# Start-up of the first FFN: token transposes by token group, gain and lambda transposes, PE warm-up and an early ACT instruction

A Trainium2 kernel in raw Bass, reviewed for correctness before it was run.

## The reference

~~~python
import math
import jax
import jax.numpy as jnp
from jax import lax
import numpy as np
D_MODEL = 2048
BATCH = 1
SEQ = 256
DEPTH = 1
DEC_BATCH = 1
DEC_SEQ = 64
PAST_LEN = 512
CHUNK = 64
Q_BLOCK = 128
EPS = 1e-6
NEG_INF = -1e30
D_FF = 5632
DA_HEADS = 8
DA_HALF = 64
DA_HEAD_DIM = 2 * DA_HALF
DA_WIDTH = DA_HEADS * DA_HEAD_DIM
MLA_HEADS = 8
Q_LORA = 512
KV_LORA = 256
QK_NOPE = 128
QK_ROPE = 64
QK_HEAD = QK_NOPE + QK_ROPE
V_HEAD = 128
MLA_WIDTH = MLA_HEADS * V_HEAD
MIX_WIDTH = DA_WIDTH + MLA_WIDTH
IN_COLS = 3 * DA_WIDTH + Q_LORA + KV_LORA + QK_ROPE
ROPE_THETA = 10000.0
kernel_name = "hymba_diffattn_mla_macaron_stream"
def _rmsnorm(x, g):
    xf = x.astype(jnp.float32)
    y = xf * lax.rsqrt(jnp.mean(xf * xf, axis=-1, keepdims=True) + EPS)
    return (y * g.astype(jnp.float32)).astype(x.dtype)
def _swiglu(x, w_gate, w_up, w_down):
    return (jax.nn.silu(x @ w_gate) * (x @ w_up)) @ w_down
def _alibi_slopes(n):
    return jnp.asarray(np.array([2.0 ** (-8.0 * (i + 1) / n) for i in range(n)], np.float32))
def _rope(x, pos):
    half = x.shape[-1] // 2
    inv = ROPE_THETA ** (-jnp.arange(half, dtype=jnp.float32) / half)
    ang = pos.astype(jnp.float32)[:, None] * inv[None, :]
    cos = jnp.cos(ang)[:, None, :]
    sin = jnp.sin(ang)[:, None, :]
    xf = x.astype(jnp.float32)
    x1, x2 = xf[..., :half], xf[..., half:]
    return jnp.concatenate([x1 * cos - x2 * sin, x1 * sin + x2 * cos], axis=-1).astype(x.dtype)
def _chunk_mask(qpos, kpos):
    return (kpos[None, :] // CHUNK) <= (qpos[:, None] // CHUNK)
def _diff_attn_core(q, qpos, k, v, kpos, lam, slopes):
    mask = _chunk_mask(qpos, kpos)
    dist = jnp.abs(qpos[:, None] - kpos[None, :]).astype(jnp.float32)
    bias = -slopes[:, None, None] * dist[None]
    scale = DA_HALF ** -0.5
    def probs(qa, ka):
        s = jnp.einsum("bqhd,bkhd->bhqk", qa, ka, preferred_element_type=jnp.float32) * scale + bias
        return jax.nn.softmax(jnp.where(mask, s, NEG_INF), axis=-1)
    a = probs(q[..., :DA_HALF], k[..., :DA_HALF]) - lam * probs(q[..., DA_HALF:], k[..., DA_HALF:])
    return jnp.einsum("bhqk,bkhd->bqhd", a.astype(v.dtype), v)
def _mla_core(q, qpos, k, v, kpos):
    mask = _chunk_mask(qpos, kpos)
    s = jnp.einsum("bqhd,bkhd->bhqk", q, k, preferred_element_type=jnp.float32) * (QK_HEAD ** -0.5)
    p = jax.nn.softmax(jnp.where(mask, s, NEG_INF), axis=-1)
    return jnp.einsum("bhqk,bkhd->bqhd", p.astype(v.dtype), v)
def _attend(fn, q, qpos, blocked):
    if not blocked:
        return fn(q, qpos)
    B, T = q.shape[0], q.shape[1]
    nb = T // Q_BLOCK
    qb = jnp.moveaxis(q.reshape((B, nb, Q_BLOCK) + q.shape[2:]), 1, 0)
    pb = qpos.reshape(nb, Q_BLOCK)
    out = lax.map(lambda a: fn(a[0], a[1]), (qb, pb))
    return jnp.moveaxis(out, 0, 1).reshape((B, T) + out.shape[3:])
def _token_mix(h, qpos, past, w_in, lq1, lk1, lq2, lk2, da_subln, q_norm, w_uq,
               kv_norm, w_ukv, w_out, layer_idx, blocked):
    B, T, _ = h.shape
    z = h @ w_in
    o1, o2, o3 = DA_WIDTH, 2 * DA_WIDTH, 3 * DA_WIDTH
    o4, o5 = o3 + Q_LORA, o3 + Q_LORA + KV_LORA
    da_q = z[..., :o1].reshape(B, T, DA_HEADS, DA_HEAD_DIM)
    da_k = z[..., o1:o2].reshape(B, T, DA_HEADS, DA_HEAD_DIM)
    da_v = z[..., o2:o3].reshape(B, T, DA_HEADS, DA_HEAD_DIM)
    c_q = z[..., o3:o4]
    c_kv = _rmsnorm(z[..., o4:o5], kv_norm)
    k_r = _rope(z[..., o5:][:, :, None, :], qpos)[:, :, 0, :]
    q_m = (_rmsnorm(c_q, q_norm) @ w_uq).reshape(B, T, MLA_HEADS, QK_HEAD)
    q_m = jnp.concatenate([q_m[..., :QK_NOPE], _rope(q_m[..., QK_NOPE:], qpos)], axis=-1)
    if past is None:
        k_all, v_all, ckv_all, kr_all = da_k, da_v, c_kv, k_r
        kpos = qpos
    else:
        ck, cv, cckv, ckr = past
        k_all = jnp.concatenate([ck, da_k], axis=1)
        v_all = jnp.concatenate([cv, da_v], axis=1)
        ckv_all = jnp.concatenate([cckv, c_kv], axis=1)
        kr_all = jnp.concatenate([ckr, k_r], axis=1)
        kpos = jnp.arange(ck.shape[1] + T, dtype=jnp.int32)
    Tk = k_all.shape[1]
    lam_init = 0.8 - 0.6 * math.exp(-0.3 * layer_idx)
    lam = (jnp.exp(jnp.sum(lq1.astype(jnp.float32) * lk1.astype(jnp.float32)))
           - jnp.exp(jnp.sum(lq2.astype(jnp.float32) * lk2.astype(jnp.float32))) + lam_init)
    slopes = _alibi_slopes(DA_HEADS)
    out_da = _attend(lambda qb, pb: _diff_attn_core(qb, pb, k_all, v_all, kpos, lam, slopes),
                     da_q, qpos, blocked)
    out_da = _rmsnorm(out_da, da_subln) * (1.0 - lam_init)
    kv = (ckv_all @ w_ukv).reshape(B, Tk, MLA_HEADS, QK_NOPE + V_HEAD)
    k_m = jnp.concatenate(
        [kv[..., :QK_NOPE], jnp.broadcast_to(kr_all[:, :, None, :], (B, Tk, MLA_HEADS, QK_ROPE))], axis=-1)
    v_m = kv[..., QK_NOPE:]
    out_mla = _attend(lambda qb, pb: _mla_core(qb, pb, k_m, v_m, kpos), q_m, qpos, blocked)
    merged = jnp.concatenate([out_da.reshape(B, T, DA_WIDTH), out_mla.reshape(B, T, MLA_WIDTH)], axis=-1)
    return merged @ w_out, (da_k, da_v, c_kv, k_r)
def _trunk(x, qpos, caches, w, blocked):
    (ffn1_norm, ffn1_w_gate, ffn1_w_up, ffn1_w_down, mix_norm, w_in,
     lq1, lk1, lq2, lk2, da_subln, q_norm, w_uq, kv_norm, w_ukv, w_out,
     ffn2_norm, ffn2_w_gate, ffn2_w_up, ffn2_w_down, final_norm) = w
    states = []
    for l in range(DEPTH):
        x = x + 0.5 * _swiglu(_rmsnorm(x, ffn1_norm[l]), ffn1_w_gate[l], ffn1_w_up[l], ffn1_w_down[l])
        past = None if caches is None else (caches[0][l], caches[1][l], caches[2][l], caches[3][l])
        y, st = _token_mix(_rmsnorm(x, mix_norm[l]), qpos, past, w_in[l], lq1[l], lk1[l], lq2[l], lk2[l],
                           da_subln[l], q_norm[l], w_uq[l], kv_norm[l], w_ukv[l], w_out[l], l, blocked)
        x = x + y
        x = x + 0.5 * _swiglu(_rmsnorm(x, ffn2_norm[l]), ffn2_w_gate[l], ffn2_w_up[l], ffn2_w_down[l])
        states.append(st)
    y = _rmsnorm(x, final_norm)
    new_state = tuple(jnp.stack([s[i] for s in states], axis=0) for i in range(4))
    return y, new_state
def setup_inputs(seed: int = 0) -> dict:
    key = jax.random.key(seed)
    ks = jax.random.split(key, 32)
    f32 = jnp.float32
    L = DEPTH
    def nrm(k, shape, scale=1.0):
        return jax.random.normal(k, shape, f32) * scale
    def gain(k, n):
        return 1.0 + 0.05 * nrm(k, (L, n))
    return {
        "x_prompt": nrm(ks[0], (BATCH, SEQ, D_MODEL)),
        "x_sample": nrm(ks[1], (DEC_BATCH, DEC_SEQ, D_MODEL)),
        "cache_da_k": nrm(ks[2], (L, DEC_BATCH, PAST_LEN, DA_HEADS, DA_HEAD_DIM)),
        "cache_da_v": nrm(ks[3], (L, DEC_BATCH, PAST_LEN, DA_HEADS, DA_HEAD_DIM)),
        "cache_mla_ckv": nrm(ks[4], (L, DEC_BATCH, PAST_LEN, KV_LORA)),
        "cache_mla_krope": nrm(ks[5], (L, DEC_BATCH, PAST_LEN, QK_ROPE)),
        "ffn1_norm": gain(ks[6], D_MODEL),
        "ffn1_w_gate": nrm(ks[7], (L, D_MODEL, D_FF), D_MODEL ** -0.5),
        "ffn1_w_up": nrm(ks[8], (L, D_MODEL, D_FF), D_MODEL ** -0.5),
        "ffn1_w_down": nrm(ks[9], (L, D_FF, D_MODEL), D_FF ** -0.5),
        "mix_norm": gain(ks[10], D_MODEL),
        "w_in": nrm(ks[11], (L, D_MODEL, IN_COLS), D_MODEL ** -0.5),
        "da_lambda_q1": nrm(ks[12], (L, DA_HALF), 0.1),
        "da_lambda_k1": nrm(ks[13], (L, DA_HALF), 0.1),
        "da_lambda_q2": nrm(ks[14], (L, DA_HALF), 0.1),
        "da_lambda_k2": nrm(ks[15], (L, DA_HALF), 0.1),
        "da_subln": gain(ks[16], DA_HEAD_DIM),
        "mla_q_norm": gain(ks[17], Q_LORA),
        "mla_w_uq": nrm(ks[18], (L, Q_LORA, MLA_HEADS * QK_HEAD), Q_LORA ** -0.5),
        "mla_kv_norm": gain(ks[19], KV_LORA),
        "mla_w_ukv": nrm(ks[20], (L, KV_LORA, MLA_HEADS * (QK_NOPE + V_HEAD)), KV_LORA ** -0.5),
        "w_out": nrm(ks[21], (L, MIX_WIDTH, D_MODEL), MIX_WIDTH ** -0.5),
        "ffn2_norm": gain(ks[22], D_MODEL),
        "ffn2_w_gate": nrm(ks[23], (L, D_MODEL, D_FF), D_MODEL ** -0.5),
        "ffn2_w_up": nrm(ks[24], (L, D_MODEL, D_FF), D_MODEL ** -0.5),
        "ffn2_w_down": nrm(ks[25], (L, D_FF, D_MODEL), D_FF ** -0.5),
        "final_norm": 1.0 + 0.05 * nrm(ks[26], (D_MODEL,)),
    }
def reference(x_prompt, x_sample, cache_da_k, cache_da_v, cache_mla_ckv, cache_mla_krope,
              ffn1_norm, ffn1_w_gate, ffn1_w_up, ffn1_w_down, mix_norm, w_in,
              da_lambda_q1, da_lambda_k1, da_lambda_q2, da_lambda_k2, da_subln,
              mla_q_norm, mla_w_uq, mla_kv_norm, mla_w_ukv, w_out,
              ffn2_norm, ffn2_w_gate, ffn2_w_up, ffn2_w_down, final_norm):
    w = (ffn1_norm, ffn1_w_gate, ffn1_w_up, ffn1_w_down, mix_norm, w_in,
         da_lambda_q1, da_lambda_k1, da_lambda_q2, da_lambda_k2, da_subln,
         mla_q_norm, mla_w_uq, mla_kv_norm, mla_w_ukv, w_out,
         ffn2_norm, ffn2_w_gate, ffn2_w_up, ffn2_w_down, final_norm)
    pos_p = jnp.arange(x_prompt.shape[1], dtype=jnp.int32)
    y_prompt, st_p = _trunk(x_prompt, pos_p, None, w, True)
    past_len = cache_da_k.shape[2]
    pos_s = past_len + jnp.arange(x_sample.shape[1], dtype=jnp.int32)
    y_sample, st_s = _trunk(x_sample, pos_s,
                            (cache_da_k, cache_da_v, cache_mla_ckv, cache_mla_krope), w, False)
    new_da_k_p, new_da_v_p, new_ckv_p, new_kr_p = st_p
    new_da_k_s, new_da_v_s, new_ckv_s, new_kr_s = st_s
    return (y_prompt, y_sample, new_da_k_p, new_da_v_p, new_ckv_p, new_kr_p,
            new_da_k_s, new_da_v_s, new_ckv_s, new_kr_s)
_drawn_inputs = setup_inputs
def setup_inputs(seed=0):
    import zlib
    import numpy as np
    out = dict(_drawn_inputs(seed))
    spreads = {}
    factors = {'cache_mla_krope': 2.711, 'da_lambda_q2': 8.0, 'mla_q_norm': 8.0, 'ffn2_norm': 3.25}
    for name, (base, spread) in spreads.items():
        noise = np.random.default_rng([zlib.crc32(name.encode()), seed]).standard_normal(out[name].shape)
        drawn = base * np.exp(spread * noise) if base else spread * noise
        out[name] = jnp.asarray(drawn.astype(out[name].dtype))
    for name, factor in factors.items():
        out[name] = (out[name] * factor).astype(out[name].dtype)
    return out
~~~

## The kernel before

This version passed the check below.

Parts that the change does not touch are left out, as marked.

~~~python
from contextlib import ExitStack
import numpy as np
import concourse.bass as bass
from concourse import mybir
F32 = mybir.dt.float32
F32R = mybir.dt.float32r
ALU = mybir.AluOpType
ACT = mybir.ActivationFunctionType
AX_X = mybir.AxisListType.X
P = 128
D = 2048
KT = D // P
SEQ = 256
DEC = 64
T = SEQ + DEC
PAST = 512
CHUNK = 64
KEYS = PAST + DEC
F = 5632
UC = 512
UK = 4
PARTS = F // UC
HEADS = 8
DH = 128
HALF = 64
QL = 512
KVL = 256
ROPE = 64
QKH = DH + ROPE
ROPE_THETA = 10000.0
EPS = 1e-6
LAM_INIT = 0.2
JOB_CC, JOB_CTOK, JOB_KV = 20, 23, 26
DA_SCALE = HALF ** -0.5
MLA_SCALE = QKH ** -0.5
NEG = -1e30
BIG = 1e30
SLOPES = [2.0 ** (-8.0 * (i + 1) / HEADS) for i in range(HEADS)]
HB = 4
RAW_SLOTS = 4
SPLIT_SLOTS = 2
TOK = [(0, P), (P, P), (SEQ, DEC)]
NTOK = T + PAST
Y_JOBS = [(j, t, r0, rows) for j in range(4) for t, (r0, rows) in enumerate(TOK)]
C_ID, C_STACK, C_SWAP = 0, 128, 192
C_COS, C_SIN, C_DIST, C_DISTS, C_ALL = 320, 640, 960, 1344, 1920
G_F1, G_MIX, G_F2, G_FIN, G_SUB, G_Q, G_KV, G_ALL = 0, 16, 32, 48, 64, 65, 69, 71
FFN_UNITS, FFN_GROUPS = 12 * PARTS, 6 * PARTS
U_Z = FFN_UNITS
U_OA = U_Z + 32
U_UQ = U_OA + 4
U_OA2 = U_UQ + 3
U_UKV = (U_OA2 + 2, U_OA2 + 4)
U_OA3 = (U_OA2 + 3, U_OA2 + 5)
U_OB = U_OA2 + 6
U_F2 = U_OB + 8
U_END = U_F2 + FFN_UNITS
GR_Z = FFN_GROUPS
GR_OA = GR_Z + 8
GR_UQ = GR_OA + 2
GR_ROPE = GR_UQ + 3
GR_OA2 = GR_ROPE + 1
GR_OA3 = GR_OA2 + 1
GR_OB = GR_OA3 + 1
GR_F2 = GR_OB + 8
H_STEPS = PARTS - 1 + 4
Z_COLS = [0, 1024, 2048, 512, 1536, 2560, 3072, 3584]
Z_WIDTH = [UC] * 7 + [KVL + ROPE]
Z_TILE = [3, 0, 1, 2]
W_ALL = 15488
X_TOK, S_ROWS, S_LROWS = 0, 11904, 12032
F_GS, F_H, F_SQ, F_ACC, F_V, F_T = 6144, 7424, 8704, 9984, 11264, 11584
# ... lines 73 to 75 left out
M_QN, M_QR, M_KN, M_VM, M_KR, M_P, M_AT, M_DG = 0, 2560, 3840, 7168, 10752, 11584, 12928, 14336
M_CQ, M_CKV, M_KRAW, M_SQ, M_V, M_Y, M_T, M_CTOK = 0, 3840, 4480, 4800, 6080, 6400, 6720, 9472
M_QRD = 14976
M_SQ2, M_CCT, M_CCKV, M_CKR, M_RT = 7168, 8192, 11584, 12608, 13120
PW = 1344
PH = SEQ + P
SEGS = [(0, SEQ), (PH, SEQ), (SEQ, P), (PH + SEQ, P), (2 * PH, KEYS)]
KV_COLS = [(0, 0, KVL + ROPE), (KVL + ROPE, KVL, ROPE)]
Y_TOK = 0
def build(nc, x_prompt, x_sample, cache_k, cache_v, cache_ckv, cache_kr,
# ... lines 86 to 91 left out
    with ctx:
        def sb(name, shape, dt):
            return ctx.enter_context(nc.sbuf_tensor(name, shape, dt))
        def sem(name):
            return ctx.enter_context(nc.semaphore(name))
        xT = sb("xT", [P, KT, T], F32)
        mov_hi = sb("mov_hi", [P, KT, T], F32R)
        mov_lo = sb("mov_lo", [P, KT, T], F32R)
        raw = sb("raw", [P, RAW_SLOTS, UK * UC], F32)
        w_hi = sb("w_hi", [P, SPLIT_SLOTS, UK * UC], F32R)
        w_lo = sb("w_lo", [P, SPLIT_SLOTS, UK * UC], F32R)
        h_hi = sb("h_hi", [P, 2 * NTOK], F32R)
        h_lo = sb("h_lo", [P, 2 * NTOK], F32R)
        work = sb("work", [P, W_ALL], F32)
        tab = sb("tab", [P, C_ALL], F32)
        ones = sb("ones", [P, P], F32)
        gains = sb("gains", [P, G_ALL], F32)
        rstd = sb("rstd", [P, T], F32)
        lamin = sb("lamin", [HALF, 6], F32)
        lam = sb("lam", [P, 10], F32)
        tok = sb("tok", [P, 12], F32)
        xs = sb("xs", [P, 12], F32)
        stat = sb("stat", [P, 2, 20], F32)
        ps = ctx.enter_context(nc.psum_tensor("ps", [P, 8, 512], F32))
        ident = tab[:, C_ID:C_ID + P]
        id_in = sem("id_in")
        tab_in = sem("tab_in")
        gains_in = sem("gains_in")
        gains_turned = sem("gains_turned")
        gains_set = sem("gains_set")
        lam_in = sem("lam_in")
        x_in = [sem(f"x_in{q}") for q in range(4)]
        first_in = [sem(f"first_in{k}") for k in range(UK - 1)]
        raw_in = [sem(f"raw_in{i}") for i in range(RAW_SLOTS)]
        ck_in = sem("ck_in")
        cv_in = sem("cv_in")
        cc_in = sem("cc_in")
        first_hi = sem("first_hi")
        first_lo = sem("first_lo")
        hi_done = sem("hi_done")
        lo_done = sem("lo_done")
        unit_used = sem("unit_used")
        drained = sem("drained")
        x_turned = sem("x_turned")
        x_copied = sem("x_copied")
        x_hi = sem("x_hi")
        x_lo = sem("x_lo")
        x_sums = sem("x_sums")
        x_mean = sem("x_mean")
        x_root = sem("x_root")
        x_spread = sem("x_spread")
        x_rstd = sem("x_rstd")
        mov_hi_done = sem("mov_hi_done")
        mov_lo_done = sem("mov_lo_done")
        squared = sem("squared")
        sq_added = sem("sq_added")
# ... lines 148 to 191 left out
        y_scaled = sem("y_scaled")
        tok_set = sem("tok_set")
        tok_sum = sem("tok_sum")
        tok_mean = sem("tok_mean")
# ... lines 196 to 205 left out
        def wk3(at, a, b, rows=slice(0, P)):
            return work[rows, at:at + a * b].rearrange("p (a b) -> p a b", a=a)
        def x_bank(j):
            return 4 + j % 4
        def y_bank(n):
# ... lines 211 to 237 left out
            return buf[:, slot, :].rearrange("p (k c) -> p k c", k=UK)[:, :, at:at + width]
        def diagonal(k):
            return wk(D_DG + P * k, P if k < 4 else 64)
        def latents(buf):
            return buf[:, :].rearrange("p (k t) -> p k t", k=2)
        def score_seg(at, width, b=0):
            if at >= 768:
                return ps[:, b + 2:b + 4, :].rearrange("p a b -> p (a b)")[:, at - 768:at - 768 + width]
            return ps[:, at // PH, at % PH:at % PH + width]
        def block_of(w, r0, c0, width=UC):
            return w[0, bass.ds(r0, UK * P), bass.ds(c0, width)].rearrange("(k p) c -> p k c", p=P)
        block = ctx.enter_context(nc.Block())
        @block.sync
        def _(sp):
            def load(n, i, src, width=UC):
                if n >= RAW_SLOTS:
                    sp.wait_ge(lo_done, n - RAW_SLOTS + 1 + 12 * i)
                dst = raw[:, n % RAW_SLOTS, :].rearrange("p (k c) -> p k c", k=UK)[:, :, 0:width]
                sp.dma_start(dst, src).then_inc(raw_in[n % RAW_SLOTS], 16)
            sp.dma_start(tab[:, 0:C_STACK], table[:, 0:C_STACK]).then_inc(id_in, 16)
            def x_load(q):
                cols = slice(UC * q, UC * q + UC)
                for t, (r0, rows) in enumerate(TOK):
                    src = x_prompt[0, r0:r0 + rows, cols] if t < 2 else x_sample[0, :, cols]
                    sp.dma_start(wk(X_TOK + t * D + UC * q, UC, slice(0, rows)), src).then_inc(x_in[q], 16)
            def ffn_loads(u0, gate, up, down):
                if u0 == 0:
                    x_load(0)
                    for k in range(UK):
                        sp.dma_start(raw[:, 0, UC * k:UC * k + UC], gate[0, P * k:P * k + P, 0:UC]
                                     ).then_inc(first_in[k] if k < UK - 1 else raw_in[0], 16)
                    for q in range(1, 4):
                        x_load(q)
                        load(q, 0, block_of(gate, UC * q, 0))
                else:
                    for q in range(4):
                        load(u0 + q, 0, block_of(gate, UC * q, 0))
                for q in range(4):
                    load(u0 + 4 + q, 0, block_of(up, UC * q, 0))
                if u0 == 0:
                    sp.dma_start(tab[:, C_STACK:C_ALL], table[:, C_STACK:C_ALL]).then_inc(tab_in, 16)
                with sp.Fori(0, PARTS - 1) as i:
                    for q in range(4):
                        load(u0 + 8 + q, i, block_of(gate, UC * q, i * UC + UC))
                    for q in range(4):
                        load(u0 + 12 + q, i, block_of(down, i * UC, UC * q))
                    for q in range(4):
                        load(u0 + 16 + q, i, block_of(up, UC * q, i * UC + UC))
                for q in range(4):
                    load(u0 + FFN_UNITS - 4 + q, 0, block_of(down, (PARTS - 1) * UC, UC * q))
            ffn_loads(0, ffn1_gate, ffn1_up, ffn1_down)
            def z_loads(z):
                for q in range(4):
                    n = U_Z + 4 * z + q
                    if z in (3, 6):
                        sp.wait_ge(lo_done, n - RAW_SLOTS + 1)
                        c = Z_COLS[z] + P * Z_TILE[q]
                        sp.dma_start(raw[:, n % RAW_SLOTS, :].rearrange("p (k c) -> p k c", k=KT),
                                     w_in[0, :, c:c + P].rearrange("(k p) c -> p k c", p=P)
                                     ).then_inc(raw_in[n % RAW_SLOTS], 16)
# ... lines 298 to 303 left out
            def ukv_load(hb):
                n = U_UKV[hb]
                sp.wait_ge(lo_done, n - RAW_SLOTS + 1)
                sp.dma_start(raw[:, n % RAW_SLOTS, :].rearrange("p (k c) -> p k c", k=2),
                             w_ukv[0, :, 1024 * hb:1024 * hb + 1024].rearrange("(k p) c -> p k c", p=P)
                             ).then_inc(raw_in[n % RAW_SLOTS], 16)
# ... lines 310 to 313 left out
            for j in range(3):
                n = U_UQ + j
                sp.wait_ge(lo_done, n - RAW_SLOTS + 1)
                for k in range(UK):
                    dst = raw[:, n % RAW_SLOTS, UC * k:UC * k + UC]
                    if j == 0:
                        dst = dst.rearrange("p (h c) -> p h c", c=ROPE)
                        src = uq[:, k, :, DH:QKH]
                    else:
                        dst = dst.rearrange("p (h c) -> p h c", c=DH)
                        src = uq[:, k, HB * (j - 1):HB * j, 0:DH]
                    sp.dma_start(dst, src).then_inc(raw_in[n % RAW_SLOTS], 16)
            for q in range(2):
                out_load(U_OA2 + q, q, 2)
# ... lines 328 to 333 left out
            ffn_loads(U_F2, ffn2_gate, ffn2_up, ffn2_down)
            for n, (j, t, r0, rows) in enumerate(Y_JOBS):
                sp.wait_ge(y_odd if n % 2 else y_even, n // 2 + 1)
                dst = (y_prompt[0, r0:r0 + rows, UC * j:UC * j + UC] if t < 2
                       else y_sample[0, :, UC * j:UC * j + UC])
                sp.dma_start(dst, wk(Y_TOK + t * D + UC * j, UC, slice(0, rows))).then_inc(y_stored, 16)
            sp.wait_ge(y_stored, 16 * 12)
            sp.wait_ge(k_stored, 16 * 6)
            sp.wait_ge(v_stored, 16 * 6)
            sp.wait_ge(ctok_stored, 16 * 6)
        @block.gpsimd
        def _(pool):
            pool.memset(ones[:, :], 1.0).then_inc(ones_set, 1)
            for c, v in enumerate((lq1, lq2, lk1, lk2)):
                pool.dma_start(wk(S_LROWS, HALF, slice(c, c + 1)), v).then_inc(lam_in, 16)
            def add_squares(e):
# ... lines 350 to 358 left out
            def store_tokens(at, width, col, dst_prompt, dst_sample, stored):
                for t, (r0, rows) in enumerate(TOK):
                    dst = (dst_prompt[r0:r0 + rows, col:col + width] if t < 2
                           else dst_sample[:, col:col + width])
# ... lines 363 to 400 left out
        def _(act):
            def hi(n, i=0, cols=None):
# ... lines 403 to 407 left out
                else:
                    for c, (to, at, w) in enumerate(cols):
                        last = act.copy(unit_cols(w_hi, n % SPLIT_SLOTS, to, w),
                                        unit_cols(raw, n % RAW_SLOTS, at, w))
# ... lines 412 to 415 left out
            def moving_hi(e, q, col):
                for j in range(4 * q, 4 * q + 4):
                    last = act.activation(mov_hi[:, j, :], xT[:, j, :], ACT.Copy, scale=gains[:, col + j:col + j + 1])
                last.then_inc(mov_hi_done, 1)
            def square(e, q):
# ... lines 421 to 428 left out
            def ffn(f, u0, g0):
# ... lines 430 to 464 left out
                for q in range(4):
                    next_hi(u0 + FFN_UNITS - 4 + q)
                    if f == 1 and q == 0:
                        act.wait_ge(tok_set, 1)
                        act.activation(tok[:, 11:12], tok[:, 10:11], ACT.Sqrt)
                    if q > 0:
                        last_steps(q - 1)
                if f == 0:
                    next_hi(U_Z)
                last_steps(3)
            def out_steps(q):
                act.wait_ge(drained, GR_OB + 4 + q + 1)
                square(2, q)
                if q == 3:
                    act.wait_ge(unit_used, U_F2)
                moving_hi(2, q, G_F2)
            for col, g, n in ((G_F1, ffn1_norm[0], KT), (G_MIX, mix_norm[0], KT), (G_F2, ffn2_norm[0], KT),
                              (G_FIN, final_norm, KT), (G_SUB, da_subln[0], 1), (G_Q, q_norm[0], 4),
                              (G_KV, kv_norm[0], 2)):
                act.dma_start(wk(S_ROWS, P, slice(col, col + n)),
                              g.rearrange("(j p) -> j p", p=P)).then_inc(gains_in, 16)
            def x_tile_hi(j):
                act.wait_ge(x_turned, j + 1)
                act.activation(mov_hi[:, j, :], ps[:, x_bank(j), 0:T], ACT.Copy,
                               scale=gains[:, G_F1 + j:G_F1 + j + 1]).then_inc(x_hi, 1)
            def first_moving_hi(q):
                for j in range(4 * q, 4 * q + 4):
                    x_tile_hi(j)
            def sum_x(t):
                rows = TOK[t][1]
                if t == 0:
                    act.wait_ge(tok_set, 1)
                    for q in range(4):
                        act.wait_ge(x_in[q], 16 * 3)
                else:
                    act.wait_ge(x_sums, t)
                act.activation(wk(F_SQ, D, slice(0, rows)), wk(X_TOK + t * D, D, slice(0, rows)), ACT.Square,
                               accum_out=xs[0:rows, t:t + 1]).then_inc(x_sums, 1)
            def x_roots():
                act.wait_ge(x_mean, 1)
                act.activation(xs[:, 3:6], xs[:, 0:3], ACT.Sqrt).then_inc(x_root, 1)
            act.wait_ge(gains_set, 1)
            for k in range(UK):
                x_tile_hi(k)
                act.wait_ge(first_in[k] if k < UK - 1 else raw_in[0], 16)
                act.copy(w_hi[:, 0, UC * k:UC * k + UC],
                         raw[:, 0, UC * k:UC * k + UC]).then_inc(first_hi if k < UK - 1 else hi_done, 1)
            ffn(0, 0, 0)
            def z_steps(z):
                for j in range(4):
                    if z % 3 or j:
                        next_hi(U_Z + 4 * z + j)
                    if z == 0 and j == 2:
                        root(1)
                    if z in (3, 6) and j == 2:
                        norm_root(z // 3, D_CKT, D_CV, 4 * T)
                    if z == 1 and j == 2:
                        act.wait_ge(lam_sum, 1)
                        act.activation(lam[:, 0:2], ps[:, 0, 0:2], ACT.Exp).then_inc(lam_exp, 1)
                    if z in (2, 5):
                        job_steps(z // 3, j)
                    if z == 7:
                        latent_steps(j)
            def drain_job(n, dst, src):
                act.wait_ge(job_ready, n + 1)
                act.copy(dst, src).then_inc(job_drained, 1)
            def exps(c, src, p, scale):
                act.wait_ge(max_ready, c + 1)
                st = stat[:, c % 2, :]
                for k, (a, w) in enumerate(SEGS):
                    last = act.activation(wk(p + a, w), src(a, w), ACT.Exp, bias=st[:, 5 + k:6 + k],
                                          scale=scale, accum_out=st[:, 10 + k:11 + k])
                last.then_inc(exp_done, 1)
            def norm_root(k, v, y, n):
# ... lines 539 to 543 left out
            def job_steps(hf, j):
                if j == 1:
                    for t, (r0, rows) in enumerate(TOK):
                        n = 10 * hf + t
                        drain_job(n, wk(D_KTOK + UC * t, UC, slice(0, rows)), ps[0:rows, job_bank(n), :])
# ... lines 549 to 561 left out
            for hf in range(2):
                for z in range(3 * hf, 3 * hf + 3):
                    z_steps(z)
                if hf == 1:
                    act.wait_ge(v_stored, 16 * 3)
                for t, (r0, rows) in enumerate(TOK):
                    n = 10 * hf + 7 + t
                    drain_job(n, wk(D_VTOK + UC * t, UC, slice(0, rows)), ps[0:rows, job_bank(n), :])
# ... lines 570 to 612 left out
            next_hi(U_OA + 3)
            for t, (r0, rows) in enumerate(TOK):
                n = JOB_CTOK + t
                drain_job(n, wk(M_CTOK + T * t, T, slice(0, rows)), ps[0:rows, job_bank(n), 0:T])
            act.wait_ge(job_drained, JOB_CTOK + 3)
            for t, (r0, rows) in enumerate(TOK):
                dc = ckv_prompt[0, 0, r0:r0 + rows, :] if t < 2 else ckv_sample[0, 0]
                dk = kr_prompt[0, 0, r0:r0 + rows, :] if t < 2 else kr_sample[0, 0]
# ... lines 621 to 630 left out
            for hb in range(2):
                next_hi(U_UKV[hb])
                jk = JOB_KV + 15 * hb
                for hh in range(HB):
                    for part, (t0, w) in enumerate(((0, T), (T, PAST))):
                        n = jk + 2 * hh + part
                        drain_job(n, wk(M_KN + NTOK * hh + t0, w), ps[:, job_bank(n), 0:w])
# ... lines 638 to 671 left out
            act.wait_ge(tok_mean, 1)
            act.activation(tok[:, 3:6], tok[:, 0:3], ACT.Sqrt).then_inc(tok_root, 1)
            act.wait_ge(tok_rstd, 1)
            for n, (j, t, r0, rows) in enumerate(Y_JOBS):
                if n % 2 == 0:
                    act.wait_ge(y_turned, n + 1)
                    act.activation(wk(Y_TOK + t * D + UC * j, UC, slice(0, rows)), ps[0:rows, y_bank(n), :], ACT.Copy,
                                   scale=tok[0:rows, 6 + t:7 + t]).then_inc(y_even, 1)
        @block.vector
        def _(dve):
# ... lines 682 to 787 left out
            dve.memset(xs[:, :], 1.0)
            dve.memset(tok[:, :], 1.0).then_inc(tok_set, 1)
            def x_tile_lo(j):
                dve.wait_ge(x_hi, j + 1)
                dve.scalar_tensor_tensor(mov_lo[:, j, :], ps[:, x_bank(j), 0:T], gains[:, G_F1 + j:G_F1 + j + 1],
                                         mov_hi[:, j, :].bitcast(F32), ALU.mult, ALU.subtract).then_inc(x_lo, 1)
            def copy_x(j):
                dve.tensor_copy(xT[:, j, :], ps[:, x_bank(j), 0:T]).then_inc(x_copied, 1)
            def x_tiles_lo(q):
                for j in range(4 * q, 4 * q + 4):
                    x_tile_lo(j)
                    copy_x(j)
            def x_norm():
                dve.wait_ge(x_sums, 3)
                dve.tensor_scalar(xs[:, 0:3], xs[:, 0:3], 1.0 / D, EPS, ALU.mult, ALU.add).then_inc(x_mean, 1)
                dve.wait_ge(x_root, 1)
                y, a, v = xs[:, 3:6], xs[:, 6:9], xs[:, 0:3]
                link(dve.reciprocal(y, y))
                link(dve.tensor_tensor(a, y, y, ALU.mult))
                link(dve.tensor_tensor(a, a, v, ALU.mult))
                link(dve.tensor_scalar(a, a, -0.5, 1.5, ALU.mult, ALU.add))
                link(dve.tensor_tensor(a, a, y, ALU.mult))
                dve.wait_ge(ones_set, 1)
                for t, (r0, rows) in enumerate(TOK):
                    last = dve.tensor_scalar(wk(F_ACC + P * t, P, slice(0, rows)), ones[0:rows, :],
                                             xs[0:rows, 6 + t:7 + t], None, ALU.mult)
                last.then_inc(x_rstd, 1)
            def x_spread_out():
                dve.wait_ge(x_spread, 1)
                dve.tensor_copy(rstd[:, :], ps[:, 4, 0:T]).then_inc(x_rstd, 1)
                dve.wait_ge(x_rstd, 2)
            dve.wait_ge(gains_turned, 1)
            dve.tensor_copy(gains[:, :], ps[:, 0, 0:G_ALL]).then_inc(gains_set, 1)
            dve.tensor_copy(lamin[:, 0:4], ps[0:HALF, 0, 128:132]).then_inc(gains_set, 1)
            dve.wait_ge(gains_set, 1)
            for k in range(UK):
                x_tile_lo(k)
                dve.wait_ge(first_hi if k < UK - 1 else hi_done, k + 1 if k < UK - 1 else 1)
                cols = slice(UC * k, UC * k + UC)
                dve.tensor_tensor(w_lo[:, 0, cols], raw[:, 0, cols], w_hi[:, 0, cols].bitcast(F32),
                                  ALU.subtract).then_inc(first_lo if k < UK - 1 else lo_done, 1)
            for j in range(4):
                copy_x(j)
            ffn(0, 0, 0)
            def z_drain(z, dst, tiles=4):
                dve.wait_ge(unit_used, U_Z + 4 * z + 4)
                dve.tensor_tensor(wk3(dst, tiles, T), bank4(GR_Z + z)[:, 0:tiles, :], over(rstd[:, :], tiles),
                                  ALU.mult).then_inc(drained, 1)
            def z_steps(z, before=None):
                for j in range(4):
                    if z % 3 or j:
                        next_lo(U_Z + 4 * z + j)
                    if z == 0 and j == 2:
                        norm(1, 4 * ((GR_Z + 1) % 2))
                    if z in (3, 6):
                        da_norm(z // 3 - 1, j)
                    if z in (4, 7):
                        da_norm(z // 3 - 1, 4 + j)
# ... lines 846 to 852 left out
            def inverse_sums(c):
# ... lines 854 to 856 left out
                return st
            def maxes(c, prompt, sample, scale):
                st = stat[:, c % 2, :]
                dve.tensor_reduce(st[:, 0:2], prompt[:, :, 0:SEQ], AX_X, ALU.max)
                dve.tensor_reduce(st[:, 2:4], prompt[:, :, SEQ:PH], AX_X, ALU.max)
                link(dve.tensor_reduce(st[:, 4:5], sample, AX_X, ALU.max))
                dve.tensor_scalar(st[:, 5:10], st[:, 0:5], -scale, None, ALU.mult).then_inc(max_ready, 1)
            def bias_and_max(h):
                if h == 0:
# ... lines 866 to 870 left out
                if h >= 2:
                    dve.wait_ge(at_ready, h - 1)
                dve.scalar_tensor_tensor(wk3(p, 2, PH), over(tab[:, C_DIST:C_DIST + PH], 2), s8,
                                         ps[:, b:b + 2, 0:PH], ALU.mult, ALU.add)
                dve.scalar_tensor_tensor(wk(p + 768, PAST), tab[:, C_DISTS:C_DISTS + PAST], s8,
                                         ps[:, b + 2, :], ALU.mult, ALU.add)
                dve.scalar_tensor_tensor(wk(p + 768 + PAST, DEC), tab[:, C_DISTS + PAST:C_DISTS + KEYS], s8,
                                         ps[:, b, PH:PH + DEC], ALU.mult, ALU.add).then_inc(biased, 1)
                dve.wait_ge(biased, h + 1)
# ... lines 880 to 896 left out
            for hf in range(2):
# ... lines 898 to 914 left out
                def da_diag(h):
# ... lines 916 to 919 left out
                    for k in range(4):
                        dve.tensor_scalar(diagonal(k), ident, st[:, 15 + k:16 + k], None, ALU.mult)
                    dve.tensor_scalar(diagonal(4), tab[:, C_STACK:C_STACK + 64], st[:, 19:20], None,
                                      ALU.mult).then_inc(diag_ready, 1)
                def copy_o(h):
# ... lines 925 to 969 left out
            z_drain(7, M_CKV, 3)
            cos, sin = tab[:, C_COS:C_COS + T], tab[:, C_SIN:C_SIN + T]
            next_lo(U_OA)
            dve.wait_ge(swap_ready, 1)
# ... lines 974 to 1053 left out
            dve.wait_ge(tok_sum, 1)
            link(dve.tensor_scalar(tok[:, 0:2], ps[:, 3, 0:2], 1.0 / D, EPS, ALU.mult, ALU.add))
            dve.tensor_scalar(tok[0:DEC, 2:3], ps[0:DEC, 3, 2:3], 1.0 / D, EPS, ALU.mult, ALU.add).then_inc(tok_mean, 1)
            dve.wait_ge(tok_root, 1)
            y, a, v = tok[:, 3:6], tok[:, 6:9], tok[:, 0:3]
            link(dve.reciprocal(y, y))
            link(dve.tensor_tensor(a, y, y, ALU.mult))
# ... lines 1061 to 1063 left out
            dve.wait_ge(tok_rstd, 1)
            for n, (j, t, r0, rows) in enumerate(Y_JOBS):
                if n % 2 == 1:
                    dve.wait_ge(y_turned, n + 1)
                    dve.tensor_scalar(wk(Y_TOK + t * D + UC * j, UC, slice(0, rows)), ps[0:rows, y_bank(n), :],
                                      tok[0:rows, 6 + t:7 + t], None, ALU.mult).then_inc(y_odd, 1)
        @block.tensor
        def _(pe):
# ... lines 1072 to 1075 left out
            def unit(n, i, g, gi, moving, first, last, tiles=4, tile_ready=None, frees=False, between=None):
# ... lines 1077 to 1081 left out
                order = ([(m, k) for m in range(tiles) for k in range(UK)] if tile_ready is None else
                         [(m, k) for k in range(UK) for m in range(tiles)])
                for at, (m, k) in enumerate(order):
                    if tile_ready is not None and m == 0:
                        tile_ready(k)
# ... lines 1087 to 1098 left out
            def add_up(e, bank):
                pe.wait_ge(sq_added, 3 * (e - 1) + 3)
                for a in range(4):
                    ins = pe.matmul(ps[:, bank, 0:T], ones[:, :], wk(F_ACC + T * a, T), start=(a == 0), stop=(a == 3))
                ins.then_inc(sum_ready, 1)
            def from_x(u, i, g, gi, e=None):
# ... lines 1105 to 1111 left out
            def first_from_x():
                def first_ready(k):
                    pe.wait_ge(x_lo, k + 1)
                    pe.wait_ge(first_lo if k < UK - 1 else lo_done, k + 1 if k < UK - 1 else 1)
                unit(0, 0, 0, 0, mov(0), True, False, tile_ready=first_ready, between={8: lambda: turn_x(1)})
                for q in range(1, 4):
                    pe.wait_ge(x_lo, 4 * q + 4)
                    unit(q, 0, 0, 0, mov(q), False, q == 3,
                         between={8: lambda q=q: turn_x(q + 1)} if q < 3 else {8: spread_rstd})
            def spread_rstd():
                pe.wait_ge(x_copied, KT)
                pe.wait_ge(x_rstd, 1)
                for t, (r0, rows) in enumerate(TOK):
                    ins = pe.matmul(ps[:, 4, r0:r0 + rows], wk(F_ACC + P * t, P, slice(0, rows)),
                                    tab[0:rows, C_ID:C_ID + rows], start=True, stop=True)
                ins.then_inc(x_spread, 1)
            def ffn(f, u0, g0):
                if f == 0:
                    first_from_x()
                    pe.wait_ge(x_rstd, 2)
                else:
                    from_x(u0, 0, g0, 0, 2)
                    pe.wait_ge(mean_ready, 2)
                from_x(u0 + 4, 0, g0 + 1, 0)
                with pe.Fori(0, PARTS - 1) as i:
                    from_x(u0 + 8, i, g0 + 2, 6 * i)
                    pe.wait_ge(h_lo_done, H_STEPS * f + 1 + i)
                    for q in range(4):
                        unit(u0 + 12 + q, i, g0 + 3 + q, 6 * i, hidden, True, True)
                    from_x(u0 + 16, i, g0 + 7, 6 * i)
                for q in range(4):
                    unit(u0 + FFN_UNITS - 4 + q, 0, g0 + FFN_GROUPS - 4 + q, 0, hidden, True, True,
                         tile_ready=(lambda k: pe.wait_ge(h_lo_done, H_STEPS * f + PARTS + k)) if q == 0 else None)
            def turn_x(q):
                pe.wait_ge(x_in[q], 16 * 3)
                for j in range(4 * q, 4 * q + 4):
                    if j >= 4:
                        pe.wait_ge(x_copied, j - 3)
                    for t, (r0, rows) in enumerate(TOK):
                        ins = pe.transpose(ps[:, x_bank(j), r0:r0 + rows],
                                           wk(X_TOK + t * D + P * j, P, slice(0, rows)), tab[0:rows, C_ID:C_ID + rows])
                    ins.then_inc(x_turned, 1)
            pe.wait_ge(ones_set, 1)
            for _ in range(10):
                pe.matmul(ps[:, 7, 0:P], ones[:, :], ones[:, :], start=True, stop=True)
            pe.wait_ge(id_in, 16)
            pe.wait_ge(gains_in, 16 * 7)
            pe.wait_ge(lam_in, 16 * 4)
            pe.transpose(ps[:, 0, 0:G_ALL], wk(S_ROWS, P, slice(0, G_ALL)), tab[0:G_ALL, 0:G_ALL])
            pe.transpose(ps[0:HALF, 0, 128:132], wk(S_LROWS, HALF, slice(0, 4)), tab[0:4, 0:4]).then_inc(gains_turned, 1)
            turn_x(0)
            pe.wait_ge(gains_set, 2)
            ffn(0, 0, 0)
            def z_tile(z, q, k0, k1):
                n = U_Z + 4 * z + q
                if k0 == 0:
                    pe.wait_ge(lo_done, n + 1)
                out = bank4(GR_Z + z)[:, Z_TILE[q], :]
                for k in range(k0, k1):
                    w = (w_hi[:, n % SPLIT_SLOTS, P * k:P * k + P], w_lo[:, n % SPLIT_SLOTS, P * k:P * k + P])
                    ins = triple(out, w, (mov_hi[:, k, :], mov_lo[:, k, :]), k == 0, k == KT - 1)
                if k1 == KT:
                    ins.then_inc(unit_used, 1)
            def z_unit(z, q):
                g = GR_Z + z
                if z == 0:
                    pe.wait_ge(mov_lo_done, q + 1)
                    if q == 3:
                        pe.wait_ge(drained, g)
                        add_up(1, 4 * ((g + 1) % 2))
                if z == 1 and q == 0:
                    pe.wait_ge(mean_ready, 1)
                if z == 2 and q == 0:
                    pe.wait_ge(lam_exp, 1)
                if z in (4, 7) and q == 0:
# ... lines 1187 to 1191 left out
                if z == 1 and q == 0:
                    pe.wait_ge(drained, GR_Z + 1)
                    pe.wait_ge(lam_sq, 1)
                    pe.matmul(ps[:, 0, 0:2], ones[0:HALF, :], lamin[:, 4:6], start=True, stop=True).then_inc(lam_sum, 1)
                if z in (3, 6) and q == 1:
                    pe.wait_ge(n_sq, z // 3)
                    for a in range(4):
                        ins = pe.matmul(ps[:, 4 * (z // 3 - 1) + a, 0:T], ones[:, :], wk(D_KT + T * a, T),
                                        start=True, stop=True)
                    ins.then_inc(n_sum, 1)
# ... lines 1202 to 1211 left out
            def latent_sum(k, bank, at, tiles):
                pe.wait_ge(n_sq, k)
                for a in range(tiles):
                    ins = pe.matmul(ps[:, bank, 0:T], ones[:, :], wk(at + T * a, T), start=(a == 0),
                                    stop=(a == tiles - 1))
                ins.then_inc(n_sum, 1)
            for hf in range(2):
                z_group(3 * hf, 1 if hf else 0)
                z_group(3 * hf + 1)
                def turn_tokens(n0, at):
                    for t, (r0, rows) in enumerate(TOK):
                        if n0 % 10 and t == 2:
                            pe.wait_ge(job_drained, n0 + 1)
# ... lines 1225 to 1304 left out
            def out_unit(n, g, q, first=True, last=True, frees=False):
                unit(n, 0, g, 0, mov(q), first, last, frees=frees)
            swap = tab[:, C_SWAP:C_SWAP + P]
            pe.wait_ge(n_mean, 3)
            pe.wait_ge(job_drained, JOB_CC + 1)
# ... lines 1310 to 1325 left out
            pe.wait_ge(n_out, 4)
            for t, (r0, rows) in enumerate(TOK):
                b = job_bank(JOB_CTOK + t)
                for a in range(2):
                    pe.transpose(ps[0:rows, b, P * a:P * a + P], wk(M_CKV + T * a + r0, rows), ident)
                pe.transpose(ps[0:rows, b, KVL:KVL + ROPE], wk(M_KR + r0, rows, slice(0, ROPE)),
                             tab[0:ROPE, C_ID:C_ID + ROPE]).then_inc(job_ready, 1)
            out_unit(U_OA + 3, GR_OA + 1, 1, first=False)
            pe.wait_ge(job_drained, JOB_CTOK + 3)
# ... lines 1335 to 1345 left out
            for hb in range(2):
# ... lines 1347 to 1362 left out
                for hh in range(HB):
                    for part, (t0, w) in enumerate(((0, T), (T, PAST))):
                        j = jk + 2 * hh + part
                        start_job(j)
# ... lines 1367 to 1480 left out
            pe.wait_ge(sq_added, 8)
            for step, at in enumerate((F_ACC, F_SQ)):
                if step:
                    pe.wait_ge(y_scaled, 2)
                    for n in range(3):
                        y_job(n)
                    pe.wait_ge(squared, 12)
                for t, (r0, rows) in enumerate(TOK):
                    for a in range(4):
                        ins = pe.matmul(ps[0:rows, 3, t:t + 1], wk(at + T * a + r0, rows), ones[:, 0:1],
# ... lines 1491 to 1513 left out
_INS = ["x_prompt", "x_sample", "cache_da_k", "cache_da_v", "cache_mla_ckv", "cache_mla_krope",
# ... lines 1515 to 1518 left out
_OUTS = [(1, SEQ, D), (1, DEC, D),
         (1, 1, SEQ, HEADS, DH), (1, 1, SEQ, HEADS, DH), (1, 1, SEQ, KVL), (1, 1, SEQ, ROPE),
         (1, 1, DEC, HEADS, DH), (1, 1, DEC, HEADS, DH), (1, 1, DEC, KVL), (1, 1, DEC, ROPE)]
def kernel(**inputs):
# ... lines 1523 to 1527 left out
    args = [nc.dram_tensor(name, a.shape, F32, kind="ExternalInput").ap() for name, a in arrays.items()]
    args += [nc.dram_tensor(f"out_{i}", shape, F32, kind="ExternalOutput").ap() for i, shape in enumerate(_OUTS)]
# ... lines 1530 to 1533 left out
~~~

## The change

The change shortens the time until the first FFN matmul. The first column block of the tokens gets one semaphore per token group, so the PE can turn groups 0 and 1 as each lands instead of waiting for all three groups, the gains and the lambdas. The gains are turned and released before the lambda rows, which arrive last. A longer PE warm-up moves to bank 0, and ACT runs a tiny scaled copy early, ahead of its first real work.

~~~diff
--- before.py
+++ after.py
@@ -119,8 +119,9 @@
         gains_in = sem("gains_in")
         gains_turned = sem("gains_turned")
         gains_set = sem("gains_set")
         lam_in = sem("lam_in")
+        x_first = [sem(f"x_first{t}") for t in range(3)]
         x_in = [sem(f"x_in{q}") for q in range(4)]
         first_in = [sem(f"first_in{k}") for k in range(UK - 1)]
         raw_in = [sem(f"raw_in{i}") for i in range(RAW_SLOTS)]
         ck_in = sem("ck_in")
@@ -258,9 +259,10 @@
             def x_load(q):
                 cols = slice(UC * q, UC * q + UC)
                 for t, (r0, rows) in enumerate(TOK):
                     src = x_prompt[0, r0:r0 + rows, cols] if t < 2 else x_sample[0, :, cols]
-                    sp.dma_start(wk(X_TOK + t * D + UC * q, UC, slice(0, rows)), src).then_inc(x_in[q], 16)
+                    sp.dma_start(wk(X_TOK + t * D + UC * q, UC, slice(0, rows)), src
+                                 ).then_inc(x_in[q] if q else x_first[t], 16)
             def ffn_loads(u0, gate, up, down):
                 if u0 == 0:
                     x_load(0)
                     for k in range(UK):
@@ -491,19 +493,21 @@
                 for j in range(4 * q, 4 * q + 4):
                     x_tile_hi(j)
             def sum_x(t):
                 rows = TOK[t][1]
+                act.wait_ge(x_first[t], 16)
                 if t == 0:
-                    act.wait_ge(tok_set, 1)
-                    for q in range(4):
+                    for q in range(1, 4):
                         act.wait_ge(x_in[q], 16 * 3)
                 else:
                     act.wait_ge(x_sums, t)
                 act.activation(wk(F_SQ, D, slice(0, rows)), wk(X_TOK + t * D, D, slice(0, rows)), ACT.Square,
                                accum_out=xs[0:rows, t:t + 1]).then_inc(x_sums, 1)
             def x_roots():
                 act.wait_ge(x_mean, 1)
                 act.activation(xs[:, 3:6], xs[:, 0:3], ACT.Sqrt).then_inc(x_root, 1)
+            act.wait_ge(tok_set, 1)
+            act.activation(tok[:, 11:12], tok[:, 10:11], ACT.Copy, scale=tok[:, 9:10])
             act.wait_ge(gains_set, 1)
             for k in range(UK):
                 x_tile_hi(k)
                 act.wait_ge(first_in[k] if k < UK - 1 else raw_in[0], 16)
@@ -817,8 +821,9 @@
                 dve.tensor_copy(rstd[:, :], ps[:, 4, 0:T]).then_inc(x_rstd, 1)
                 dve.wait_ge(x_rstd, 2)
             dve.wait_ge(gains_turned, 1)
             dve.tensor_copy(gains[:, :], ps[:, 0, 0:G_ALL]).then_inc(gains_set, 1)
+            dve.wait_ge(gains_turned, 2)
             dve.tensor_copy(lamin[:, 0:4], ps[0:HALF, 0, 128:132]).then_inc(gains_set, 1)
             dve.wait_ge(gains_set, 1)
             for k in range(UK):
                 x_tile_lo(k)
@@ -1144,23 +1149,32 @@
                          tile_ready=(lambda k: pe.wait_ge(h_lo_done, H_STEPS * f + PARTS + k)) if q == 0 else None)
             def turn_x(q):
                 pe.wait_ge(x_in[q], 16 * 3)
                 for j in range(4 * q, 4 * q + 4):
-                    if j >= 4:
-                        pe.wait_ge(x_copied, j - 3)
-                    for t, (r0, rows) in enumerate(TOK):
-                        ins = pe.transpose(ps[:, x_bank(j), r0:r0 + rows],
-                                           wk(X_TOK + t * D + P * j, P, slice(0, rows)), tab[0:rows, C_ID:C_ID + rows])
+                    pe.wait_ge(x_copied, j - 3)
+                    for t in range(3):
+                        ins = turn_tile(j, t)
                     ins.then_inc(x_turned, 1)
+            def turn_tile(j, t):
+                r0, rows = TOK[t]
+                return pe.transpose(ps[:, x_bank(j), r0:r0 + rows],
+                                    wk(X_TOK + t * D + P * j, P, slice(0, rows)), tab[0:rows, C_ID:C_ID + rows])
             pe.wait_ge(ones_set, 1)
-            for _ in range(10):
-                pe.matmul(ps[:, 7, 0:P], ones[:, :], ones[:, :], start=True, stop=True)
+            for _ in range(18):
+                pe.matmul(ps[:, 0, 0:P], ones[:, :], ones[:, :], start=True, stop=True)
             pe.wait_ge(id_in, 16)
+            for t in range(2):
+                pe.wait_ge(x_first[t], 16)
+                for j in range(4):
+                    turn_tile(j, t)
             pe.wait_ge(gains_in, 16 * 7)
+            pe.transpose(ps[:, 0, 0:G_ALL], wk(S_ROWS, P, slice(0, G_ALL)),
+                         tab[0:G_ALL, 0:G_ALL]).then_inc(gains_turned, 1)
+            pe.wait_ge(x_first[2], 16)
+            for j in range(4):
+                turn_tile(j, 2).then_inc(x_turned, 1)
             pe.wait_ge(lam_in, 16 * 4)
-            pe.transpose(ps[:, 0, 0:G_ALL], wk(S_ROWS, P, slice(0, G_ALL)), tab[0:G_ALL, 0:G_ALL])
             pe.transpose(ps[0:HALF, 0, 128:132], wk(S_LROWS, HALF, slice(0, 4)), tab[0:4, 0:4]).then_inc(gains_turned, 1)
-            turn_x(0)
             pe.wait_ge(gains_set, 2)
             ffn(0, 0, 0)
             def z_tile(z, q, k0, k1):
                 n = U_Z + 4 * z + q
~~~

## The check

The check is the build for the chip, then a run in the instruction-level simulator with its race detector on. The run must end, and the outputs must be finite and agree with the reference within bounds. The ways it can end:

A. it passes
B. a data race: two accesses to the same memory (SBUF, PSUM or DRAM) that nothing orders, a PSUM bank conflict among them
C. a semaphore race: a wait that different increments can meet, or an increment or clear that is not ordered with a wait and can change what the wait sees
D. deadlock or hang: instructions wait on each other for ever, whether the build finds the cycle, the simulator stops, or the run times out
E. NaN or inf turns up in an output or on the way
F. wrong values: finite, but they differ from the reference by more than the check allows
G. a read of memory that was never written or still holds another tile's data, or an access out of bounds
H. the build refuses the kernel: no space, an operand or instruction that the hardware rules do not allow, or a check of the builder such as low-precision accumulation
I. the chip stops the program with an error

## The review, before the run

**Bank 0 during start-up (least trusted).** The old code issued both small transposes and incremented `gains_turned` only on the second. DVE therefore read bank 0 when the PE was done with it.

The new code increments `gains_turned` on the gains transpose into `ps[:, 0, 0:G_ALL]`. DVE then runs `dve.tensor_copy(gains[:, :], ps[:, 0, 0:G_ALL])` after `dve.wait_ge(gains_turned, 1)`.

Meanwhile the PE waits for `x_first[2]`, turns four tiles into banks 4 to 7, and waits for `lam_in`. It then writes `ps[0:HALF, 0, 128:132]`.

Those waits are all on DMAs. None depends on DVE, and the PE's first wait on `gains_set` comes after the lambda transpose. So nothing orders DVE's read of bank 0 (partitions 0–127, columns 0–70) before the PE's write of bank 0 (partitions 0–63, columns 128–131).

The bytes are disjoint, but bank and quadrants 0 and 1 are shared. The Trainium skill's "PSUM — Partial Sum Buffer" page says that two engines on one bank and quadrant collide even at disjoint columns, and that the guard must be by bank.

The new `dve.wait_ge(gains_turned, 2)` protects only the lambda copy. In time, the four transposes and the lambda DMA probably leave DVE long enough to finish. That is luck rather than an order, and a detector that works by ordering and by bank would report it. A detector that compares only bytes would not.

**Banks 4–7.** The PE writes groups 0 and 1 for j = 0..3, then group 2 with `.then_inc(x_turned, 1)` per j. PE order means `x_turned >= j + 1` covers all 320 columns of bank `4 + j`. ACT reads bank 4 while the PE may be writing bank 5, which are different banks. DVE reads after `x_hi`. Safe.

**Later `turn_x`.** It is now called only with q = 1..3, so j >= 4 and dropping the `if` leaves `x_copied >= j - 3` correct. `turn_tile` is defined before any call that reaches it.

**Token semaphores.** Each `x_first[t]` gets one DMA of 16, and both waits ask for 16. `x_in[1..3]` still get 3 × 16 and are waited at 48. `x_in[0]` has no increment left, and no visible wait uses it. `sum_x(t)` waits for its own group's `x_first[t]` and, at t = 0, for the other three blocks. Every column it squares has landed.

**`gains_turned` and `gains_set`.** Each has two increments, all from one in-order engine. ACT's wait at 1 can be met only by the gains copy. The PE's wait at 2 holds the first unit's write to bank 0 until both copies finish.

**`tok_set`.** DVE's memset of `xs` precedes that of `tok`, which increments. ACT's wait, now before its first compute, covers the `accum_out` writes to `xs` as well. The new activation reads columns 9 and 10 (both 1.0) and writes column 11. The later Sqrt overwrites column 11, a whole FFN and many cross-engine waits afterwards. Safe.

**Warm-up.** Eighteen matmuls into `ps[:, 0, 0:P]` precede the gains transpose on the same engine. They no longer use bank 7, which is now written early.

**Deadlock.** The PE waits only on DMAs and `ones_set` until `gains_set`. DVE waits on the PE, and ACT waits on DVE's early memset. SP issues the first token loads without waiting. There is no cycle.

**Shapes and uninitialised reads.** The transposes keep their old operands. `id_in` covers the identity columns in use, and every PSUM column that is read has been written. Numerics are unchanged.

A 38%, B 54%, C 2%, D 2%, E 0.5%, F 1.5%, G 1%, H 0.5%, I 0.5%.

Forecast: B

## The result

The version failed with a data race.

~~~text
PsumBankConflict: PSUM bank conflict (core 0): DVE READ(ps) and the earlier PE WRITE(ps) both use PSUM bank 0, partitions 0-31, and nothing orders them: the earlier instruction is PE instruction #32 and engine DVE is only synchronized with PE instructions through #27. Two engines may not access one 2048-byte PSUM bank within the same 32-partition quadrant at the same time, reads included and whether or not their bytes overlap (here partitions 0-63 on PE and 0-127 on DVE): the bank is one single-ported RAM per partition and the hardware does not arbitrate. On trn2 the NEFF runs to completion and NRT reports TRAINIUM_NC_ERROR_TYPE_PSUM_COLLISION (NRT_EXEC_COMPLETED_WITH_ERR, code 1004), a colliding read can return corrupted data and a colliding Activation or DVE write is mostly dropped; measured for every pairing of a PE write, an Activation read or write and a DVE read or write in one block, clean across quadrants and across banks. Order the two with a semaphore wait, or put them on different banks. (neuron-cc's scheduler fences such pairs, in a pass concourse does not run; Tile serializes the accesses to each PSUM bank.)
Prior Instruction I-2430 :  PE Matmult wait:S[lam_in]>=64 out=[dt.float32@ps_set+128:[[4096, 64], [1, 4]]] in=[dt.float32@tab_set:[[1920, 4], [1, 4]], dt.float32@work_set+12032:[[15488, 4], [1, 64]]] start_tensor_calc=True stop_tensor_calc=True is_transpose=True tile_size=(32, 64) tile_position=(0, 0)  update:S[gains_turned]++1
Current Instruction I-1405 : DVE TensorCopy wait:S[gains_turned]>=1 out=[dt.float32@gains_set:[[71, 128], [1, 71]]] in=[dt.float32@ps_set:[[4096, 128], [1, 71]]]  update:S[gains_set]++1
~~~

## The repair

A later version passed the same check. Against the failing version:

~~~diff
--- before.py
+++ after.py
@@ -817,19 +817,19 @@
                                              xs[0:rows, 6 + t:7 + t], None, ALU.mult)
                 last.then_inc(x_rstd, 1)
             def x_spread_out():
                 dve.wait_ge(x_spread, 1)
                 dve.tensor_copy(rstd[:, :], ps[:, 4, 0:T]).then_inc(x_rstd, 1)
                 dve.wait_ge(x_rstd, 2)
             dve.wait_ge(gains_turned, 1)
             dve.tensor_copy(gains[:, :], ps[:, 0, 0:G_ALL]).then_inc(gains_set, 1)
             dve.wait_ge(gains_turned, 2)
-            dve.tensor_copy(lamin[:, 0:4], ps[0:HALF, 0, 128:132]).then_inc(gains_set, 1)
+            dve.tensor_copy(lamin[:, 0:4], ps[0:HALF, 1, 0:4]).then_inc(gains_set, 1)
             dve.wait_ge(gains_set, 1)
             for k in range(UK):
                 x_tile_lo(k)
                 dve.wait_ge(first_hi if k < UK - 1 else hi_done, k + 1 if k < UK - 1 else 1)
                 cols = slice(UC * k, UC * k + UC)
                 dve.tensor_tensor(w_lo[:, 0, cols], raw[:, 0, cols], w_hi[:, 0, cols].bitcast(F32),
                                   ALU.subtract).then_inc(first_lo if k < UK - 1 else lo_done, 1)
             for j in range(4):
                 copy_x(j)
@@ -1167,19 +1167,19 @@
                 for j in range(4):
                     turn_tile(j, t)
             pe.wait_ge(gains_in, 16 * 7)
             pe.transpose(ps[:, 0, 0:G_ALL], wk(S_ROWS, P, slice(0, G_ALL)),
                          tab[0:G_ALL, 0:G_ALL]).then_inc(gains_turned, 1)
             pe.wait_ge(x_first[2], 16)
             for j in range(4):
                 turn_tile(j, 2).then_inc(x_turned, 1)
             pe.wait_ge(lam_in, 16 * 4)
-            pe.transpose(ps[0:HALF, 0, 128:132], wk(S_LROWS, HALF, slice(0, 4)), tab[0:4, 0:4]).then_inc(gains_turned, 1)
+            pe.transpose(ps[0:HALF, 1, 0:4], wk(S_LROWS, HALF, slice(0, 4)), tab[0:4, 0:4]).then_inc(gains_turned, 1)
             pe.wait_ge(gains_set, 2)
             ffn(0, 0, 0)
             def z_tile(z, q, k0, k1):
                 n = U_Z + 4 * z + q
                 if k0 == 0:
                     pe.wait_ge(lo_done, n + 1)
                 out = bank4(GR_Z + z)[:, Z_TILE[q], :]
                 for k in range(k0, k1):
                     w = (w_hi[:, n % SPLIT_SLOTS, P * k:P * k + P], w_lo[:, n % SPLIT_SLOTS, P * k:P * k + P])
~~~

## Which parts matter

Each of these was run through the same check:

- only the part of the repair at lines 826 to 826 (from `dve.tensor_copy(lamin[:, 0:4], ps[0:HALF, 0, 128:132]).then_inc(gains_`) of the failing version: failed with a data race, as before
- only the part of the repair at lines 1176 to 1176 (from `pe.transpose(ps[0:HALF, 0, 128:132], wk(S_LROWS, HALF, slice(0, 4)), t`) of the failing version: read memory that it had not written, or went out of bounds ("RuntimeError: Attempt to read data for psum tensor ps (id: 1) accessed memory that's uninitialized")

## Why

**The fault.** Bank 0 of `ps` holds the results of two small PE transposes: the gains in columns 0–70 and the lambda rows in columns 128–131. Before the change, one increment of `gains_turned`, on the second transpose, released both to DVE. PE writing of bank 0 was therefore over before DVE read it.

The change puts an increment on the gains transpose as well:

`tab[0:G_ALL, 0:G_ALL]).then_inc(gains_turned, 1)`

DVE now passes `dve.wait_ge(gains_turned, 1)` and may run `dve.tensor_copy(gains[:, :], ps[:, 0, 0:G_ALL])`, on partitions 0–127. The PE goes on to four `turn_tile(j, 2)` transposes and then to `pe.transpose(ps[0:HALF, 0, 128:132], ...)`, on partitions 0–63 of the same bank. Its waits on the way are `x_first[2]` and `lam_in`, both fed by DMAs. Its wait on `gains_set` comes only after the lambda transpose. Nothing orders DVE's read and this write, in either direction.

**The tool's numbers.** Count PE matmuls and transposes from one: 18 warm-up matmuls, 8 transposes for token groups 0 and 1, then the gains transpose as the 27th. Four group-2 transposes are 28 to 31, and the lambda transpose is the 32nd. The message says DVE is synchronized "through #27" and the conflicting write is "PE instruction #32". The printed instructions agree: the prior one waits on `S[lam_in]>=64`, the current one on `S[gains_turned]>=1`.

The columns do not overlap. The conflict is over the bank within a 32-partition quadrant.

**The repair.** The PE line now writes `ps[0:HALF, 1, 0:4]`, in bank 1, so the unordered write no longer shares a bank with the gains read. The DVE line reads the lambdas from the same new place.

The partial runs separate the two roles:

- With only the DVE line changed, the PE still writes bank 0 and the run fails with a data race as before.
- With only the PE line changed, the run gets as far as a read of uninitialised PSUM instead. DVE still reads columns 128–131 of bank 0, which nothing has written by then in the code shown. The warm-up fills only columns 0–127, and the gains transpose fills 0–70.

So the PE line removes the race, and the DVE line keeps the data path whole. Both are needed.

This is a cure. The two accesses use different banks, and the existing `dve.wait_ge(gains_turned, 2)` orders the lambda read after the lambda write. `pe.wait_ge(gains_set, 2)` still holds the first FFN unit back until both copies are done.

The per-group token semaphores, the longer warm-up and its move to bank 0, the early activation and the reordered `turn_tile` calls stay in the passing version unchanged. They are not faults.

A PE wait on `gains_set` at 1 before the lambda transpose should also order the pair (not run).

**Not settled.** The runs do not show whether the two accesses overlapped in simulated time. The message rests on the missing order.

## On a chip

Yes, if the two accesses overlap. The Trainium skill's "PSUM — Partial Sum Buffer" page reports that a TensorE write and a VectorE read in one bank and quadrant raise `PSUM_COLLISION` (status 1004) even at disjoint columns, and that colliding reads mostly return wrong data, here the gains. Nothing shown tells whether the timing on a chip would bring them together.

## The review in hindsight

The review was right. The deciding step was to take the new early increment of `gains_turned` and list what the PE waits on between there and its next write to bank 0: "Those waits are all on DMAs. None depends on DVE". It then compared banks and quadrants rather than bytes, and saw that "The new `dve.wait_ge(gains_turned, 2)` protects only the lambda copy."

One flaw is real. It guessed that the delay would "probably leave DVE long enough to finish", with no times worked out. The report lists the lambda transpose as the prior instruction and the gains copy as the current one, which gives that guess no support. The 38% left on a pass had one stated ground, a detector that compares only bytes, although the page it cited states the rule by bank and the check counts a PSUM bank conflict as a data race.

## What to carry to other kernels

When a change splits one semaphore release into an early and a late one, list every write the producer still makes after the early increment. Compare it with the released reader by PSUM bank and 32-partition quadrant, not by columns. A later wait on the consumer orders only what follows it and does not by itself hold the producer's next write back. When one result moves to another bank, move its write and its read together, and check what else uses that bank.
